# A change to a kernel

A Trainium2 kernel in Tile for eight cores. Each change is traced through the code before it is run; then its result is given, and at the end why.

## The reference

~~~python
import math
import jax, jax.numpy as jnp
from jax import lax
import numpy as np
D_MODEL = 2048
BATCH = 1
SEQ = 256
DEPTH = 1
HEAD_DIM = 128
ATTN_WIDTH = D_MODEL // 2
N_ATTN_HEADS = ATTN_WIDTH // HEAD_DIM
CONV_WIDTH = D_MODEL - ATTN_WIDTH
CONV_K = 3
IN_WIDTH = 3 * ATTN_WIDTH + 3 * CONV_WIDTH
D_FF = ((8 * D_MODEL // 3 + 255) // 256) * 256
N_MOD = 9
Q_BLOCK = 128
FFN_RES = 0.5
EPS = 1e-6
kernel_name = "hymba_stickbreak_shortconv_macaron_adaln"
def rms_norm(h):
    hf = h.astype(jnp.float32)
    hf = hf * lax.rsqrt(jnp.mean(hf * hf, axis=-1, keepdims=True) + EPS)
    return hf.astype(h.dtype)
def rms_norm_gain(h, gain):
    return rms_norm(h) * gain
def modulate(h, shift, scale):
    return h * (1.0 + scale[:, None, :]) + shift[:, None, :]
def swiglu(h, w_gu, w_down):
    gate, up = jnp.split(h @ w_gu, 2, axis=-1)
    return (jax.nn.silu(gate) * up) @ w_down
def stick_breaking_attention(q, k, v):
    seq = q.shape[2]
    inv_sqrt_d = 1.0 / math.sqrt(q.shape[-1])
    qf = q.astype(jnp.float32)
    kf = k.astype(jnp.float32)
    outs = []
    for b in range(seq // Q_BLOCK):
        t0, t1 = b * Q_BLOCK, (b + 1) * Q_BLOCK
        z = jnp.einsum('bhtd,bhsd->bhts', qf[:, :, t0:t1], kf[:, :, :t1]) * inv_sqrt_d
        t_idx = t0 + jnp.arange(Q_BLOCK)[:, None]
        s_idx = jnp.arange(t1)[None, :]
        causal = s_idx < t_idx
        log_fail = jnp.where(causal, jax.nn.log_sigmoid(-z), 0.0)
        log_tail = lax.cumsum(log_fail, axis=3, reverse=True) - log_fail
        a = jnp.where(causal, jnp.exp(jax.nn.log_sigmoid(z) + log_tail), 0.0)
        outs.append(jnp.einsum('bhts,bhsd->bhtd', a.astype(v.dtype), v[:, :, :t1]))
    return jnp.concatenate(outs, axis=2)
def causal_short_conv(u, w):
    ch = u.shape[-1]
    return lax.conv_general_dilated(
        u, w[:, None, :], window_strides=(1,), padding=[(CONV_K - 1, 0)],
        dimension_numbers=('NWC', 'WIO', 'NWC'), feature_group_count=ch)
def hybrid_mixer(h, w_in, q_norm_w, k_norm_w, conv_w, w_out):
    bsz, seq, _ = h.shape
    proj = h @ w_in
    offs = np.cumsum([ATTN_WIDTH, ATTN_WIDTH, ATTN_WIDTH, CONV_WIDTH, CONV_WIDTH])
    q, k, v, gate_b, gate_c, u = jnp.split(proj, list(offs), axis=-1)
    def heads(t):
        return t.reshape(bsz, seq, N_ATTN_HEADS, HEAD_DIM)
    q = rms_norm_gain(heads(q), q_norm_w).transpose(0, 2, 1, 3)
    k = rms_norm_gain(heads(k), k_norm_w).transpose(0, 2, 1, 3)
    v = heads(v).transpose(0, 2, 1, 3)
    attn = stick_breaking_attention(q, k, v).transpose(0, 2, 1, 3).reshape(bsz, seq, ATTN_WIDTH)
    conv = gate_b * causal_short_conv(gate_c * u, conv_w)
    return jnp.concatenate([attn, conv], axis=-1) @ w_out
def setup_float32(seed: int = 0) -> dict:
    key = jax.random.key(0)
    ks = jax.random.split(key, 13)
    f32 = jnp.float32
    def nrm(k, shape, scale):
        return jax.random.normal(k, shape, f32) * scale
    return {
        "x": nrm(ks[0], (BATCH, SEQ, D_MODEL), 1.0),
        "c": nrm(ks[1], (BATCH, D_MODEL), 1.0),
        "w_ada": nrm(ks[2], (DEPTH, D_MODEL, N_MOD * D_MODEL), 0.5 * D_MODEL ** -0.5),
        "b_ada": nrm(ks[3], (DEPTH, N_MOD * D_MODEL), 0.02),
        "w1_gu": nrm(ks[4], (DEPTH, D_MODEL, 2 * D_FF), D_MODEL ** -0.5),
        "w1_down": nrm(ks[5], (DEPTH, D_FF, D_MODEL), D_FF ** -0.5),
        "w_in": nrm(ks[6], (DEPTH, D_MODEL, IN_WIDTH), D_MODEL ** -0.5),
        "q_norm_w": 1.0 + nrm(ks[7], (DEPTH, HEAD_DIM), 0.02),
        "k_norm_w": 1.0 + nrm(ks[8], (DEPTH, HEAD_DIM), 0.02),
        "conv_w": nrm(ks[9], (DEPTH, CONV_K, CONV_WIDTH), CONV_K ** -0.5),
        "w_out": nrm(ks[10], (DEPTH, D_MODEL, D_MODEL), D_MODEL ** -0.5),
        "w2_gu": nrm(ks[11], (DEPTH, D_MODEL, 2 * D_FF), D_MODEL ** -0.5),
        "w2_down": nrm(ks[12], (DEPTH, D_FF, D_MODEL), D_FF ** -0.5),
    }
def reference_float32(x, c, w_ada, b_ada, w1_gu, w1_down, w_in, q_norm_w, k_norm_w,
              conv_w, w_out, w2_gu, w2_down):
    c_act = jax.nn.silu(c)
    for l in range(DEPTH):
        mod = c_act @ w_ada[l] + b_ada[l]
        (sh1, sc1, g1, sh2, sc2, g2, sh3, sc3, g3) = jnp.split(mod, N_MOD, axis=-1)
        h = modulate(rms_norm(x), sh1, sc1)
        x = x + FFN_RES * g1[:, None, :] * swiglu(h, w1_gu[l], w1_down[l])
        h = modulate(rms_norm(x), sh2, sc2)
        x = x + g2[:, None, :] * hybrid_mixer(h, w_in[l], q_norm_w[l], k_norm_w[l], conv_w[l], w_out[l])
        h = modulate(rms_norm(x), sh3, sc3)
        x = x + FFN_RES * g3[:, None, :] * swiglu(h, w2_gu[l], w2_down[l])
    return x
_drawn_inputs = setup_float32
def setup_float32(seed=0):
    import zlib
    import numpy as np
    out = dict(_drawn_inputs(seed))
    spreads = {}
    factors = {'q_norm_w': 28.813, 'k_norm_w': 25.244}
    for name, (base, spread) in spreads.items():
        noise = np.random.default_rng([zlib.crc32(name.encode()), seed]).standard_normal(out[name].shape)
        drawn = base * np.exp(spread * noise) if base else spread * noise
        out[name] = __import__('jax').numpy.asarray(drawn.astype(out[name].dtype))
    for name, factor in factors.items():
        out[name] = (out[name] * factor).astype(out[name].dtype)
    return out
def setup_inputs():
    return {k: jnp.asarray(v).astype(jnp.bfloat16) for k, v in setup_float32(0).items()}
def reference(**inputs):
    out = reference_float32(**{k: v.astype(jnp.float32) for k, v in inputs.items()})
    return jax.tree.map(lambda v: v.astype(jnp.bfloat16), out)
~~~

## The kernel

This version passes the check below.

~~~python
from concourse import mybir, bass
BF = mybir.dt.bfloat16
F32 = mybir.dt.float32
ACT = mybir.ActivationFunctionType
ALU = mybir.AluOpType
ET = mybir.EngineType
EPS = 1e-6
D = 2048
FF = 704
QUEUE = 800000
def input_shard_spec():
    ax = ("core_a", "core_b", "hbm")
    return {"w1_down": (None, ax, None), "w2_down": (None, ax, None), "w_in": (None, None, "core_a")}
def kernel(tc, ins, outs):
    nc = tc.nc
    out = outs[0]
    pid = None
    issued = []
    def dma(out, in_):
        i = nc.sync.dma_start(out=out, in_=in_)
        size = max(out.nbytes(), 1 << 15)
        ahead = 0
        for j, n in reversed(issued):
            ahead += n
            if ahead > QUEUE:
                tc.add_manual_dep(i.ins, j.ins.name, mybir.DependencyInfo(mybir.DependencyClass.Sync, mybir.DependencyReason.DATA), reason="load queue")
                break
        issued.append((i, size))
        return i
    v, s, g, pe = nc.vector, nc.scalar, nc.gpsimd, nc.tensor
    with tc.sbuf_pool(name="sb", bufs=1) as sb, tc.psum_pool(name="pp", bufs=8) as pp:
        def ps(cols=512, dt=F32):
            return pp.tile([128, cols], dt, name="ps", tag="ps")
        def T(shape, dt, name, **kw):
            return sb.tile(shape, dt, name=name, **kw)
        r_ss = [T([128, 8, 2], F32, "r_ss0")] + [T([128, 8, 1], F32, f"r_ss{k}") for k in range(1, 5)]
        bufU = [T([128, 2048], BF, f"bufU{h}") for h in range(2)]
        bufP = [T([128, 2048], BF, f"bufP{h}") for h in range(2)]
        bufH = [T([128, 2064 - 16 * h], BF, f"bufH{h}") for h in range(2)]
        view = lambda b, f: b[:, 0:8 * f].rearrange("p (r f) -> p r f", r=8)
        r_h1 = [view(bufU[i], 256) for i in range(2)]
        r_fin = r_h1
        r_a1 = [view(bufP[h], 256) for h in range(2)]
        r_a2 = r_a1
        r_mx = r_a1
        r_h2 = [view(bufH[h], 258 - 2 * h) for h in range(2)]
        r_h3 = r_h2
        r_ss = [r[:] for r in r_ss]
        recvs = r_ss + [b[:] for b in bufU + bufP + bufH]
        w_gu = T([128, 16, 2, FF], BF, "w_gu")
        w_mx = T([128, 16, 128], BF, "w_mx")
        w_dn = T([128, 6, D], BF, "w_dn")
        w_in = T([128, 16, 768], BF, "w_in")
        w_out = T([128, 16, 256], BF, "w_out")
        ada = {}
        ORDER = [1, 0, 2, 4, 3, 5, 7, 6, 8]
        brow = T([128, 256], BF, "brow")
        xin = T([128, 2, 256], BF, "xin")
        cin = T([128, 16], BF, "cin")
        cw = T([128, 2, 3], BF, "cw")
        sel = T([128, 8], F32, "sel")
        isat = T([128, 1], F32, "isat")
        qkw = T([128, 2], BF, "qkw")
        def load_ada(k):
            m = ORDER[k]
            ada[k] = T([128, 16, 256], BF, f"ada{k}", tag=f"ada{k % 3}")
            for a in range(4):
                dma(out=ada[k][:, 4 * a:4 * a + 4, :], in_=ins["w_ada"][0].rearrange("(p k) n -> p k n", k=16)[:, 4 * a:4 * a + 4, bass.ds(pid * 256 + D * m, 256)])
        def load_gu(w):
            wv = w_gu[:].rearrange("p (r i) h f -> p i r h f", i=2)
            gv = w.rearrange("(r i p) n -> p i r n", p=128, i=2)
            for i in range(2):
                for q in range(4):
                    for hf in range(2):
                        if small:
                            small.pop(0)()
                        dma(out=wv[:, i, 2 * q:2 * q + 2, hf, :], in_=gv[:, i, 2 * q:2 * q + 2, bass.ds(pid * FF + 5632 * hf, FF)])
        def mix_gu():
            for q in range(2):
                for hf in range(2):
                    v.tensor_copy(w_mx[:, 8 * q:8 * q + 8, 64 * hf:64 * hf + 64], w_gu[:, 8 * q:8 * q + 8, hf, 640:704])
        def load_dn(w, c0=0):
            for c in range(c0, 5):
                for e in range(2):
                    dma(out=w_dn[:, c, 1024 * e:1024 * e + 1024], in_=w[128 * c:128 * c + 128, 1024 * e:1024 * e + 1024])
            dma(out=w_dn[64:128, 5, :], in_=w[640:704, :])
        def load_cw(a):
            dma(out=cw[:, a, :], in_=ins["conv_w"][0].rearrange("k n -> n k")[bass.ds((pid & 3) * 256 + 128 * a, 128), :])
        small = [
            lambda: None,
            lambda: None,
            lambda: None,
            lambda: None,
            lambda: load_cw(0),
            lambda: load_cw(1),
            lambda: dma(out=qkw[:, 0:1], in_=ins["q_norm_w"].rearrange("o n -> n o")),
            lambda: dma(out=qkw[:, 1:2], in_=ins["k_norm_w"].rearrange("o n -> n o")),
            lambda: dma(out=isat[:], in_=sel[:, bass.ds(pid, 1)]),
        ]
        v.memset(brow[:], 0.0)
        v.memset(sel[:, 0:4], 1.0)
        v.memset(sel[:, 4:8], 0.0)
        v.memset(w_dn[0:64, 5, :], 0.0)
        for e in range(2):
            dma(out=w_dn[:, 0, 1024 * e:1024 * e + 1024], in_=ins["w1_down"][0, 0:128, 1024 * e:1024 * e + 1024])
        dma(out=cin[:], in_=ins["c"][0].rearrange("(p k) -> p k", k=16))
        pid = nc.sync.partition_id()
        dma(out=xin[:], in_=ins["x"][0].rearrange("(h p) n -> p h n", p=128)[:, :, bass.ds(pid * 256, 256)])
        load_ada(0)
        dma(out=brow[0:9, :], in_=ins["b_ada"][0].rearrange("(m n) -> m n", m=9)[:, bass.ds(pid * 256, 256)])
        load_ada(1)
        load_gu(ins["w1_gu"][0])
        load_dn(ins["w1_down"][0], 1)
        load_ada(2)
        def load_in():
            inv = ins["w_in"][0].rearrange("(k p) n -> p k n", p=128)
            for ty in range(3):
                for a in range(4):
                    dma(out=w_in[:, 4 * a:4 * a + 4, 256 * ty:256 * ty + 256], in_=inv[:, 4 * a:4 * a + 4, bass.ds((pid & 3) * 256 + 1024 * ty, 256)])
        def load_out():
            for a in range(4):
                dma(out=w_out[:, 4 * a:4 * a + 4, :], in_=ins["w_out"][0].rearrange("(k p) n -> p k n", p=128)[:, 4 * a:4 * a + 4, bass.ds(pid * 256, 256)])
        ident = T([128, 128], BF, "ident")
        identF = T([128, 128], F32, "identF")
        oneD = T([128, 128], BF, "oneD")
        onesF = T([128, 128], F32, "onesF")
        ones1 = T([128, 1], BF, "ones1")
        nhalf = T([128, 4], F32, "nhalf")
        maskM = T([128, 128], BF, "maskM")
        zer = T([128, 257], F32, "zer")
        s.preload_act_table(ACT.Silu)
        g.memset(identF[:], 0.0)
        g.affine_select(out=identF[:], in_=identF[:], compare_op=ALU.not_equal, fill=1.0, base=0, pattern=[[-1, 128]], channel_multiplier=1)
        g.memset(maskM[:], 0.0)
        g.affine_select(out=maskM[:], in_=maskM[:], compare_op=ALU.is_gt, fill=-1e30, base=0, pattern=[[-1, 128]], channel_multiplier=1)
        v.tensor_copy(ident[:], identF[:])
        v.memset(onesF[:], 1.0)
        v.memset(ones1[:], 1.0)
        v.memset(oneD[:], 1.0 / 128)
        v.memset(nhalf[:], -0.5)
        v.memset(zer[:], 0.0)
        v.memset(zer[:, 0:1], 1.0)
        with tc.collective(replica_groups=[list(range(8))], shared_outs=recvs, sems=24) as cc:
            semi = [0]
            def bcast(dst, src, a2a=False):
                sem = cc.sems[semi[0]]
                semi[0] += 1
                kw = dict(rearrange="R p S f -> S p R f") if a2a else dict(repeat="R p f -> S p R f")
                n = cc.remote_dma_broadcast_einops(dst, src[:], remote_sem=sem, **kw)
                return lambda: cc.wait_inc(sem, n, acquire=[dst])
            with tc.manual_schedule(engines={ET.PE, ET.SP, ET.Activation, ET.DVE, ET.Pool}):
                body(nc, tc, ins, out, locals())
def body(nc, tc, ins, out, L):
    v, s, g, pe = nc.vector, nc.scalar, nc.gpsimd, nc.tensor
    T, ps, bcast = L["T"], L["ps"], L["bcast"]
    ident, identF, oneD, onesF, ones1, nhalf, maskM, zer = (L[k] for k in ("ident", "identF", "oneD", "onesF", "ones1", "nhalf", "maskM", "zer"))
    w_gu, w_mx, w_dn, w_in, w_out, ada, ORDER, brow = (L[k] for k in ("w_gu", "w_mx", "w_dn", "w_in", "w_out", "ada", "ORDER", "brow"))
    xin, cin, cw, qkw, isat = (L[k] for k in ("xin", "cin", "cw", "qkw", "isat"))
    r_ss, r_h1, r_a1, r_h2, r_mx, r_h3, r_a2, r_fin = (L[k] for k in ("r_ss", "r_h1", "r_a1", "r_h2", "r_mx", "r_h3", "r_a2", "r_fin"))
    mm = pe.matmul
    load_ada, load_in, load_out, load_gu, load_dn = (L[k] for k in ("load_ada", "load_in", "load_out", "load_gu", "load_dn"))
    mix_gu = L["mix_gu"]
    cact = T([128, 16], BF, "cact")
    s.activation(cact[:], cin[:], ACT.Silu)
    def warm(n):
        p = ps()
        for _ in range(n):
            mm(p[:], lhsT=oneD[:], rhs=oneD[:].unsqueeze(1).to_broadcast([128, 4, 128]), start=True, stop=True)
    mod = {}
    def mods(k):
        m = ORDER[k]
        p = ps(2)
        for i in range(2):
            for kk in range(16):
                mm(p[:, i:i + 1], lhsT=ada[k][:, kk, 128 * i:128 * i + 128], rhs=cact[:, kk:kk + 1], start=(kk == 0), stop=False)
            mm(p[:, i:i + 1], lhsT=brow[:, 128 * i:128 * i + 128], rhs=ident[:, m:m + 1], start=False, stop=True)
        t = T([128, 2], F32, f"mod{m}")
        if m in (1, 4, 7):
            v.tensor_scalar(t[:], p[:], 1.0, None, ALU.add)
        elif m in (2, 8):
            v.tensor_scalar(t[:], p[:], 0.5, None, ALU.mult)
        else:
            v.tensor_copy(t[:], p[:])
        mod[m] = t
    X0 = T([128, 2, 256], F32, "X0", tag="Xa")
    X1 = T([128, 2, 256], F32, "X1")
    pt = ps(512, BF)
    for i in range(2):
        for h in range(2):
            pe.transpose(pt[:, 256 * i + 128 * h:256 * i + 128 * h + 128], xin[:, h, 128 * i:128 * i + 128], ident[:])
    v.tensor_copy(X0[:].rearrange("p i t -> p (i t)"), pt[:])
    def ssq_sq(k, X, halves):
        t0, t1 = 128 * halves[0], 128 * halves[-1] + 128
        sq = T([128, 2, t1 - t0], BF, f"sq{k}", tag="sq", bufs=1)
        s.activation(sq[:], X[:, :, t0:t1], ACT.Square, scale=D ** -0.5)
        return sq
    def ssq_mm(k, sq):
        n = sq.shape[-1] // 128
        p = ps(2)
        for a in range(n):
            for i in range(2):
                mm(p[:, a:a + 1], lhsT=sq[:, i, 128 * a:128 * a + 128], rhs=ones1[:], start=(i == 0), stop=(i == 1))
        ss = T([128, n], F32, f"ss{k}")
        v.tensor_scalar(ss[:], p[:, 0:n], EPS / 8, None, ALU.add)
        return bcast(r_ss[k], ss)
    def norm_recv(k, wait, n):
        wait()
        ms = T([128, n], F32, f"ms{k}")
        v.tensor_reduce(ms[:], r_ss[k].rearrange("p r n -> p n r"), mybir.AxisListType.X, ALU.add)
        r = T([128, n], F32, f"r{k}")
        g.tensor_tensor(r[:], ms[:], nhalf[:, 0:n], ALU.pow)
        p = ps(256)
        for a in range(n):
            dg = T([128, 128], F32, f"dg{k}_{a}", tag=f"dg{a}")
            v.tensor_scalar(dg[:], identF[:], r[:, a:a + 1], None, ALU.mult)
            mm(p[:, 128 * a:128 * a + 128], lhsT=onesF[:], rhs=dg[:], start=True, stop=True)
        return p
    def norm_bc(k, wait):
        p = norm_recv(k, wait, 1)
        rs = T([128, 128], F32, f"rs{k}", tag=f"rs{(k - 1) % 2}")
        s.activation(rs[:], p[:, 0:128], ACT.Copy)
        return rs
    def h_send(k, h, X, sc, sh, dst):
        n = 129 - h
        hb = T([128, 2, n], BF, f"hb{k}")
        if h == 0:
            v.tensor_copy(hb[:, :, 128:129], sh[:].rearrange("p (i o) -> p i o", o=1))
        s.activation(hb[:, 0, 0:128], X[:, 0, 128 * h:128 * h + 128], ACT.Copy, scale=sc[:, 0:1])
        v.tensor_scalar(hb[:, 1, 0:128], X[:, 1, 128 * h:128 * h + 128], sc[:, 1:2], None, ALU.mult)
        return bcast(dst, hb[:].rearrange("p i t -> p (i t)"))
    def hk(buf, h, kc):
        n = 129 - h
        return buf[h][:, kc // 2, n * (kc % 2):n * (kc % 2) + n]
    w = ssq_mm(0, ssq_sq(0, X0, [0, 1]))
    mods(0)
    load_ada(3)
    R = norm_recv(0, w, 2)
    xr = T([128, 2, 256], F32, "xr", tag="P")
    for i in range(2):
        v.tensor_tensor(xr[:, i, :], X0[:, i, :], R[:], ALU.mult)
    mods(1)
    load_ada(4)
    load_in()
    hb1 = T([128, 2, 256], BF, "hb1")
    s.activation(hb1[:, 0, :], xr[:, 0, :], ACT.Identity, scale=mod[1][:, 0:1], bias=mod[0][:, 0:1])
    v.tensor_scalar(hb1[:, 1, :], xr[:, 1, :], mod[1][:, 1:2], mod[0][:, 1:2], ALU.mult, ALU.add)
    h1w = [bcast(r_h1[i], hb1[:, i, :]) for i in range(2)]
    pg = [ps() for _ in range(6)]
    warm(8)
    for i in range(2):
        h1w[i]()
        for r in range(8):
            kc = 2 * r + i
            rhs = r_h1[i][:, r, :]
            last = kc == 15
            for c in range(5):
                for hf in range(2):
                    mm(pg[c][:, 256 * hf:256 * hf + 256], lhsT=w_gu[:, kc, hf, 128 * c:128 * c + 128], rhs=rhs,
                       start=(kc == 0 and hf == 0), stop=last, skip_group_check=True)
    mix_gu()
    for kc in range(16):
        mm(pg[5][:, 0:256], lhsT=w_mx[:, kc, :], rhs=r_h1[kc % 2][:, kc // 2, :], start=(kc == 0), stop=(kc == 15))
    act = T([128, 6, 256], BF, "act")
    v.memset(act[0:64, 5, :], 0.0)
    def glu(gp, up, dst, lo=0, src_lo=None):
        n = dst.shape[-1]
        sg = T([128, 256], F32, "sg", tag="sg", bufs=2)
        s.activation(sg[lo:128, 0:n], gp, ACT.Silu)
        v.tensor_tensor(dst, sg[lo:128, 0:n], up, ALU.mult)
    for c in range(5):
        glu(pg[c][:, 0:256], pg[c][:, 256:512], act[:, c, :])
    glu(pg[5][0:64, 0:256], pg[5][64:128, 0:256], act[64:128, 5, :], lo=64)
    load_out()
    dsrc = [T([128, 8, 256], BF, f"dsrc{h}") for h in range(2)]
    def down_q(h, q):
        p = ps()
        for b in range(4):
            kc = 4 * q + b
            for c in range(6):
                mm(p[:, 128 * b:128 * b + 128], lhsT=w_dn[:, c, 128 * kc:128 * kc + 128], rhs=act[:, c, 128 * h:128 * h + 128], start=(c == 0), stop=(c == 5))
        o = dsrc[h][:, 2 * q:2 * q + 2, :].rearrange("p s f -> p (s f)")
        if q % 2:
            s.activation(o, p[:], ACT.Copy)
        else:
            v.tensor_copy(o, p[:])
    def sum8(recv, wait):
        wait()
        p = ps(256)
        for r in range(8):
            mm(p[:], lhsT=ident[:], rhs=recv[:, r, :], start=(r == 0), stop=(r == 7))
        return p
    def resid(X, p, gain, Xp, h):
        for i in range(2):
            v.scalar_tensor_tensor(X[:, i, 128 * h:128 * h + 128], p[:, 128 * i:128 * i + 128], gain[:, i:i + 1], Xp[:, i, 128 * h:128 * h + 128], ALU.mult, ALU.add)
    s.preload_act_table(ACT.Sigmoid)
    h2w, ssw = [None, None], [None, None]
    def mid(h, w):
        p = sum8(r_a1[h], w)
        resid(X1, p, mod[2], X0, h)
    def pay(h):
        h2w[h] = h_send(1 + h, h, X1, mod[4], mod[3], r_h2[h])
        st[h]["sq"] = ssq_sq(1 + h, X1, [h])
    def mid2(h):
        ssw[h] = ssq_mm(1 + h, st[h]["sq"])
    cvg = T([128, 1], F32, "cvg")
    g.tensor_scalar(cvg[:], isat[:], -1.0, 1.0, ALU.mult, ALU.add)
    cwf = T([128, 2, 3], F32, "cwf")
    g.tensor_scalar(cwf[:], cw[:], cvg[:], None, ALU.mult)
    qkf = T([128, 1], F32, "qkf")
    g.tensor_tensor(qkf[:], qkw[:, 0:1], qkw[:, 1:2], ALU.mult)
    g.tensor_scalar(qkf[:], qkf[:], 128 ** -0.5, -1.0, ALU.mult, ALU.add)
    g.tensor_scalar(qkf[:], qkf[:], isat[:], 1.0, ALU.mult, ALU.add)
    cu = T([128, 2, 258], BF, "cu")
    g.memset(cu[:, :, 0:2], 0.0)
    cdiag = T([128, 3, 2, 128], BF, "cdiag")
    for k in range(3):
        for a in range(2):
            v.tensor_scalar(cdiag[:, k, a, :], ident[:], cwf[:, a, k:k + 1], None, ALU.mult)
    kT = T([128, 2, 256], BF, "kT")
    vS = T([128, 2, 256], BF, "vS")
    p_ = T([128, 2, 258], F32, "p_")
    P = T([128, 2, 258], F32, "P")
    shw = T([128, 3, 2], F32, "shw")
    shq = T([128, 2], F32, "shq")
    st = [dict(), dict()]
    def proj(h, slot, blocks=(0, 1)):
        if slot == 0:
            h2w[h]()
        n = 129 - h
        if 0 in blocks:
            st[h][slot] = ps()
        p = st[h][slot]
        for a in blocks:
            for kc in range(16):
                mm(p[:, n * a:n * a + n], lhsT=w_in[:, kc, 256 * slot + 128 * a:256 * slot + 128 * a + 128], rhs=hk(r_h2, h, kc), start=(kc == 0), stop=(kc == 15))
    def ev(h, slot):
        d = st[h]
        n = 129 - h
        pv = d[slot][:, 0:2 * n].rearrange("p (a t) -> p a t", a=2)
        if h == 0:
            v.tensor_copy(shw[:, slot, :].rearrange("p (a o) -> p a o", o=1), pv[:, :, 128:129])
            if slot == 0:
                v.tensor_scalar(shq[:], shw[:, 0, :], qkf[:], None, ALU.mult)
        t = T([128, 2, 128], F32, f"t{h}{slot}", tag=f"t{slot}")
        v.tensor_tensor(t[:], pv[:, :, 0:128], d["R"][:].unsqueeze(1).to_broadcast([128, 2, 128]), ALU.mult)
        if slot == 0:
            qT = T([128, 2, 128], BF, f"qT{h}")
            sq = T([128, 2, 128], BF, f"sqq{h}", tag="sqq")
            for a in range(2):
                s.activation(sq[:, a, :], t[:, a, :], ACT.Square, bias=shw[:, 0, a:a + 1])
            for a in range(2):
                s.activation(qT[:, a, :], t[:, a, :], ACT.Identity, scale=qkf[:], bias=shq[:, a:a + 1])
            d.update(qT=qT, sqq=sq)
        elif slot == 1:
            kk = T([128, 2, 128], F32, f"kk{h}", tag="kk")
            sq = T([128, 2, 128], BF, f"sqk{h}", tag="sqk")
            for a in range(2):
                s.activation(sq[:, a, :], t[:, a, :], ACT.Square, bias=shw[:, 1, a:a + 1])
            for a in range(2):
                v.tensor_scalar(kk[:, a, :], t[:, a, :], shw[:, 1, a:a + 1], None, ALU.add)
            d.update(kk=kk, sqk=sq)
        else:
            vT = T([128, 2, 128], BF, f"vT{h}")
            for a in range(2):
                s.activation(vT[:, a, :], t[:, a, :], ACT.Identity, bias=shw[:, 2, a:a + 1])
            d.update(vT=vT)
            v.tensor_tensor(cu[:, :, 2 + 128 * h:130 + 128 * h], d["kk"][:], vT[:], ALU.mult)
    def qn1(h):
        d = st[h]
        p = ps(4)
        for e, sq in enumerate((d["sqq"], d["sqk"])):
            for a in range(2):
                mm(p[:, 2 * e + a:2 * e + a + 1], lhsT=sq[:, a, :], rhs=oneD[:, 0:1], start=True, stop=True)
        ms = T([128, 4], F32, f"msk{h}")
        v.tensor_scalar(ms[:], p[:, 0:4], EPS, None, ALU.add)
        rq = T([128, 6], F32, f"rq{h}")
        g.tensor_tensor(rq[:, 0:4], ms[:], nhalf[:, 0:4], ALU.pow)
        g.tensor_scalar(rq[:, 4:6], rq[:, 0:2], -1.0, None, ALU.mult)
        d.update(rq=rq)
    def qn2(h):
        d = st[h]
        p = ps(256)
        for a in range(2):
            dg = T([128, 128], F32, f"dgk{h}{a}", tag=f"dg{a}")
            v.tensor_scalar(dg[:], identF[:], d["rq"][:, 2 + a:3 + a], None, ALU.mult)
            mm(p[:, 128 * a:128 * a + 128], lhsT=onesF[:], rhs=dg[:], start=True, stop=True)
        v.tensor_tensor(kT[:, :, 128 * h:128 * h + 128], d["kk"][:], p[:].rearrange("p (a t) -> p a t", a=2), ALU.mult)
    def vtr(h):
        d = st[h]
        p = ps(256, BF)
        for a in range(2):
            pe.transpose(p[:, 128 * a:128 * a + 128], d["vT"][:, a, :], ident[:])
        s.activation(vS[:, :, 128 * h:128 * h + 128], p[:].rearrange("p (a t) -> p a t", a=2), ACT.Copy)
    def zz(h):
        d = st[h]
        N = 128 * (h + 1)
        z = ps()
        sg = T([128, 2, 256], F32, f"sz{h}", tag="sz")
        at = T([128, 2, 256], BF, f"at{h}", tag="at")
        g.memset(p_[:, :, N:N + 1], 0.0)
        for a in range(2):
            mm(z[:, 256 * a + N - 128:256 * a + N], lhsT=ident[:], rhs=maskM[:], start=(a == 0), stop=False, skip_group_check=True)
            mm(z[:, 256 * a:256 * a + N], lhsT=d["qT"][:, a, :], rhs=kT[:, a, 0:N], start=False, stop=True, skip_group_check=True)
        for a in range(2):
            zv = z[:, 256 * a:256 * a + N]
            s.activation(p_[:, a, 0:N], zv, ACT.Sigmoid, scale=d["rq"][:, 4 + a:5 + a])
            s.activation(sg[:, a, 0:N], zv, ACT.Sigmoid, scale=d["rq"][:, a:a + 1])
            v.tensor_tensor_scan(P[:, a, 1:N + 1][:, ::-1], p_[:, a, 1:N + 1][:, ::-1], zer[:, 0:N], 0.0, ALU.mult, ALU.add)
            v.tensor_tensor(at[:, a, 0:N], sg[:, a, 0:N], P[:, a, 1:N + 1], ALU.mult)
        d.update(at=at)
    def conv(h):
        d = st[h]
        p = ps(256)
        for a in range(2):
            for k in range(3):
                mm(p[:, 128 * a:128 * a + 128], lhsT=cdiag[:, k, a, :], rhs=cu[:, a, k + 128 * h:k + 128 + 128 * h], start=(k == 0), stop=(k == 2))
        y = T([128, 256], F32, f"y{h}", tag="y")
        v.tensor_tensor(y[:], p[:], d["qT"][:].rearrange("p a t -> p (a t)"), ALU.mult)
        d.update(y=y)
    def aT(h):
        d = st[h]
        pa = ps(512, BF)
        for a in range(2):
            for b in range(h + 1):
                pe.transpose(pa[:, 256 * a + 128 * b:256 * a + 128 * b + 128], d["at"][:, a, 128 * b:128 * b + 128], ident[:])
        t_ = T([128, 2, 256], BF, f"aT{h}", tag="aT")
        N = 128 * (h + 1)
        pv = pa[:].rearrange("p (a s) -> p a s", a=2)
        s.activation(t_[:, 0, 0:N], pv[:, 0, 0:N], ACT.Copy)
        v.tensor_copy(t_[:, 1, 0:N], pv[:, 1, 0:N])
        d.update(aT=t_)
    def av(h):
        d = st[h]
        po = ps(256)
        for a in range(2):
            for b in range(h + 1):
                mm(po[:, 128 * a:128 * a + 128], lhsT=vS[:, a, 128 * b:128 * b + 128], rhs=d["aT"][:, a, 128 * b:128 * b + 128], start=(b == 0), stop=(b == h))
        ob = T([128, 256], BF, f"ob{h}")
        v.scalar_tensor_tensor(ob[:], po[:], isat[:], d["y"][:], ALU.mult, ALU.add)
        d["w"] = bcast(r_mx[h], ob)
    h3w, ss3 = [None, None], [None, None]
    X2 = T([128, 2, 256], F32, "X2", tag="Xa")
    def outp(h):
        st[h]["w"]()
        p = ps(256)
        for i in range(2):
            for kc in range(16):
                mm(p[:, 128 * i:128 * i + 128], lhsT=w_out[:, kc, 128 * i:128 * i + 128], rhs=r_mx[h][:, kc // 2, 128 * (kc % 2):128 * (kc % 2) + 128], start=(kc == 0), stop=(kc == 15))
        resid(X2, p, mod[5], X1, h)
        h3w[h] = h_send(3 + h, h, X2, mod[7], mod[6], r_h3[h])
        st[h]["sq3"] = ssq_sq(3 + h, X2, [h])
    def outp2(h):
        ss3[h] = ssq_mm(3 + h, st[h]["sq3"])
    for q in range(4):
        down_q(0, q)
    wA = bcast(r_a1[0], dsrc[0], a2a=True)
    mods(2)
    load_ada(5)
    down_q(1, 0)
    down_q(1, 1)
    mods(3)
    load_ada(6)
    mid(0, wA)
    mods(4)
    load_ada(7)
    load_gu(ins["w2_gu"][0])
    pay(0)
    down_q(1, 2)
    down_q(1, 3)
    wB = bcast(r_a1[1], dsrc[1], a2a=True)
    mid2(0)
    proj(0, 0)
    st[0]["R"] = norm_bc(1, ssw[0])
    mid(1, wB)
    pay(1)
    ev(0, 0)
    proj(0, 1)
    mid2(1)
    ev(0, 1)
    proj(0, 2)
    qn1(0)
    ev(0, 2)
    proj(1, 0)
    vtr(0)
    qn2(0)
    proj(1, 1, (0,))
    st[1]["R"] = norm_bc(2, ssw[1])
    ev(1, 0)
    zz(0)
    conv(0)
    proj(1, 1, (1,))
    ev(1, 1)
    proj(1, 2, (0,))
    aT(0)
    qn1(1)
    proj(1, 2, (1,))
    av(0)
    ev(1, 2)
    mods(5)
    load_ada(8)
    load_dn(ins["w2_down"][0])
    qn2(1)
    vtr(1)
    mods(6)
    zz(1)
    s.preload_act_table(ACT.Silu)
    conv(1)
    mods(7)
    outp(0)
    aT(1)
    outp2(0)
    av(1)
    act2 = act
    shg = T([128, 11], F32, "shg")
    late = T([128, 6144], F32, "late", tag="w_in")
    pgs = [None, None]
    rs3 = [None, None]
    def blk(h, j):
        n, per = 129 - h, 3 + h
        return pgs[h][j // per], n * (j % per)
    def up2(h, ki):
        kc = 2 * (ki % 8) + ki // 8
        n = 129 - h
        if ki == 0:
            h3w[h]()
            pgs[h] = [ps() for _ in range(4 - h)]
        for j in range(10):
            p, o = blk(h, j)
            mm(p[:, o:o + n], lhsT=w_gu[:, kc, j % 2, 128 * (j // 2):128 * (j // 2) + 128], rhs=hk(r_h3, h, kc),
               start=(ki == 0 and o == 0), stop=(ki == 15), skip_group_check=True)
    def up2_mix(h):
        n = 129 - h
        p, o = blk(h, 10)
        for kc in range(16):
            mm(p[:, o:o + n], lhsT=w_mx[:, kc, :], rhs=hk(r_h3, h, kc), start=(kc == 0 and o == 0), stop=(kc == 15), skip_group_check=True)
    def glu2(h):
        n, per = 129 - h, 3 + h
        rs = rs3[h]
        tt = late[:, 1536 * h:1536 * h + 1408].rearrange("p (j t) -> p j t", t=128)
        done = 0
        for q in range(4 - h):
            m = min(per, 11 - per * q)
            pv = pgs[h][q][:, 0:n * m].rearrange("p (j t) -> p j t", t=n)
            if h == 0:
                v.tensor_copy(shg[:, per * q:per * q + m].rearrange("p (j o) -> p j o", o=1), pv[:, :, 128:129])
            v.tensor_tensor(tt[:, per * q:per * q + m, :], pv[:, :, 0:128], rs[:].unsqueeze(1).to_broadcast([128, m, 128]), ALU.mult)
            while done < 6 and (2 * done + 1 if done < 5 else 10) < per * q + m:
                c = done
                done += 1
                jg, ju = (2 * c, 2 * c + 1) if c < 5 else (10, 10)
                lo = 0 if c < 5 else 64
                hi = 128 if c < 5 else 64
                sg = T([128, 256], F32, "sg", tag="sg", bufs=2)
                s.activation(sg[lo:128, 0:128], tt[0:hi, jg, :], ACT.Silu, bias=shg[0:hi, jg:jg + 1])
                v.scalar_tensor_tensor(act2[lo:128, c, 128 * h:128 * h + 128], tt[lo:128, ju, :], shg[lo:128, ju:ju + 1], sg[lo:128, 0:128], ALU.add, ALU.mult)
    LAG = 4
    for k in range(16 + LAG):
        if k < 16:
            up2(0, k)
        if k == 1:
            outp(1)
            rs3[0] = norm_bc(3, ss3[0])
            outp2(1)
        if k >= LAG:
            up2(1, k - LAG)
        if k == 10:
            rs3[1] = norm_bc(4, ss3[1])
        if k == 15:
            mix_gu()
            up2_mix(0)
            glu2(0)
    up2_mix(1)
    glu2(1)
    mods(8)
    pG = ps(256)
    for i in range(2):
        dg = T([128, 128], F32, f"dgg{i}", tag=f"dg{i}")
        v.tensor_scalar(dg[:], identF[:], mod[8][:, i:i + 1], None, ALU.mult)
        mm(pG[:, 128 * i:128 * i + 128], lhsT=onesF[:], rhs=dg[:], start=True, stop=True)
    G3 = late[:, 3072:3328]
    s.activation(G3, pG[:], ACT.Copy)
    X2t = late[:, 4096:4608].rearrange("p (h f) -> p h f", h=2)
    for h in range(2):
        px = ps(256)
        for i in range(2):
            mm(px[:, 128 * i:128 * i + 128], lhsT=X2[:, i, 128 * h:128 * h + 128], rhs=identF[:], start=True, stop=True)
        s.activation(X2t[:, h, :], px[:], ACT.Copy)
    pd = [None, None]
    for c in (0, 1, 2, 3, 4, 5):
        for h in range(2):
            if c == 0:
                pd[h] = [ps() for _ in range(4)]
            for n in range(4):
                mm(pd[h][n][:], lhsT=act2[:, c, 128 * h:128 * h + 128], rhs=w_dn[:, c, 512 * n:512 * n + 512], start=(c == 0), stop=(c == 5))
    dw = []
    for h in range(2):
        for n in range(4):
            o = dsrc[h][:, 2 * n:2 * n + 2, :].rearrange("p s f -> p (s f)")
            if n % 2:
                s.activation(o, pd[h][n][:], ACT.Copy)
            else:
                v.tensor_copy(o, pd[h][n][:])
        dw.append(bcast(r_a2[h], dsrc[h], a2a=True))
    fw = []
    for h in range(2):
        p = sum8(r_a2[h], dw[h])
        t = late[:, 3328 + 256 * h:3584 + 256 * h]
        v.tensor_tensor(t, p[:], G3, ALU.mult)
        fo = T([128, 256], BF, f"fo{h}")
        v.tensor_tensor(fo[:], t, X2t[:, h, :], ALU.add)
        fw.append(bcast(r_fin[h], fo))
    for h in range(2):
        fw[h]()
        nc.sync.dma_start(out=out[0, 128 * h:128 * h + 128, :], in_=r_fin[h].rearrange("p r f -> p (r f)"))
~~~

## The check

Each version is built for the chip and then run in the instruction-level simulator with its race detector on. The run must end, and the outputs must be finite and agree with the reference within bounds. A version can fail by a data race, a semaphore race, a deadlock, NaN or inf, wrong values, a read of memory that it has not written, or a refusal by the build. The simulator fills memory that was never written with NaN and refuses most reads of bytes that still belong to an earlier tile. Tile gives a tile its slot at its first write; tiles of one tag take their slots in the order in which the code first writes them, while other ready work may be reordered; a deadlock over slots is found when the kernel is built.

## Change 1, to the kernel above

~~~diff
--- before.py
+++ after.py
@@ -33,17 +33,17 @@
             return pp.tile([128, cols], dt, name="ps", tag="ps")
         def T(shape, dt, name, **kw):
             return sb.tile(shape, dt, name=name, **kw)
-        r_ss = [T([128, 8, 2], F32, "r_ss0")] + [T([128, 8, 1], F32, f"r_ss{k}") for k in range(1, 5)]
+        r_ss = [T([128, 8, 2], F32, "r_ss0")]
         bufU = [T([128, 2048], BF, f"bufU{h}") for h in range(2)]
         bufP = [T([128, 2048], BF, f"bufP{h}") for h in range(2)]
-        bufH = [T([128, 2064 - 16 * h], BF, f"bufH{h}") for h in range(2)]
+        bufH = [T([128, 2080 - 16 * h], BF, f"bufH{h}") for h in range(2)]
         view = lambda b, f: b[:, 0:8 * f].rearrange("p (r f) -> p r f", r=8)
         r_h1 = [view(bufU[i], 256) for i in range(2)]
         r_fin = r_h1
         r_a1 = [view(bufP[h], 256) for h in range(2)]
         r_a2 = r_a1
         r_mx = r_a1
-        r_h2 = [view(bufH[h], 258 - 2 * h) for h in range(2)]
+        r_h2 = [view(bufH[h], 260 - 2 * h) for h in range(2)]
         r_h3 = r_h2
         r_ss = [r[:] for r in r_ss]
         recvs = r_ss + [b[:] for b in bufU + bufP + bufH]
@@ -194,19 +194,17 @@
         sq = T([128, 2, t1 - t0], BF, f"sq{k}", tag="sq", bufs=1)
         s.activation(sq[:], X[:, :, t0:t1], ACT.Square, scale=D ** -0.5)
         return sq
-    def ssq_mm(k, sq):
+    def ssq_mm(sq, dst):
         n = sq.shape[-1] // 128
         p = ps(2)
         for a in range(n):
             for i in range(2):
                 mm(p[:, a:a + 1], lhsT=sq[:, i, 128 * a:128 * a + 128], rhs=ones1[:], start=(i == 0), stop=(i == 1))
-        ss = T([128, n], F32, f"ss{k}")
-        v.tensor_scalar(ss[:], p[:, 0:n], EPS / 8, None, ALU.add)
-        return bcast(r_ss[k], ss)
-    def norm_recv(k, wait, n):
-        wait()
+        v.tensor_scalar(dst, p[:, 0:n], EPS / 8, None, ALU.add)
+    def norm_recv(k, src):
+        n = src.shape[-1]
         ms = T([128, n], F32, f"ms{k}")
-        v.tensor_reduce(ms[:], r_ss[k].rearrange("p r n -> p n r"), mybir.AxisListType.X, ALU.add)
+        v.tensor_reduce(ms[:], src.rearrange("p r n -> p n r"), mybir.AxisListType.X, ALU.add)
         r = T([128, n], F32, f"r{k}")
         g.tensor_tensor(r[:], ms[:], nhalf[:, 0:n], ALU.pow)
         p = ps(256)
@@ -215,26 +213,34 @@
             v.tensor_scalar(dg[:], identF[:], r[:, a:a + 1], None, ALU.mult)
             mm(p[:, 128 * a:128 * a + 128], lhsT=onesF[:], rhs=dg[:], start=True, stop=True)
         return p
-    def norm_bc(k, wait):
-        p = norm_recv(k, wait, 1)
+    def norm_bc(k, h):
+        p = norm_recv(k, r_h2[h][:, :, 258 - 2 * h:260 - 2 * h].bitcast(F32))
         rs = T([128, 128], F32, f"rs{k}", tag=f"rs{(k - 1) % 2}")
         s.activation(rs[:], p[:, 0:128], ACT.Copy)
         return rs
-    def h_send(k, h, X, sc, sh, dst):
+    def h_send(k, h, X, sc, sh, dst, fill=lambda: None):
         n = 129 - h
-        hb = T([128, 2, n], BF, f"hb{k}")
+        hb = T([128, 2 * n + 2], BF, f"hb{k}", tag=f"hb{h}")
+        hv = hb[:, 0:2 * n].rearrange("p (i t) -> p i t", i=2)
+        x = X[:, :, 128 * h:128 * h + 128]
+        sq = ssq_sq(k, X, [h])
         if h == 0:
-            v.tensor_copy(hb[:, :, 128:129], sh[:].rearrange("p (i o) -> p i o", o=1))
-        s.activation(hb[:, 0, 0:128], X[:, 0, 128 * h:128 * h + 128], ACT.Copy, scale=sc[:, 0:1])
-        v.tensor_scalar(hb[:, 1, 0:128], X[:, 1, 128 * h:128 * h + 128], sc[:, 1:2], None, ALU.mult)
-        return bcast(dst, hb[:].rearrange("p i t -> p (i t)"))
+            v.tensor_copy(hv[:, :, 128:129], sh[:].rearrange("p (i o) -> p i o", o=1))
+        s.activation(hv[:, 0, 0:128], x[:, 0, :], ACT.Copy, scale=sc[:, 0:1])
+        v.tensor_scalar(hv[:, 1, 0:128], x[:, 1, :], sc[:, 1:2], None, ALU.mult)
+        fill()
+        ssq_mm(sq, hb[:, 2 * n:2 * n + 2].bitcast(F32))
+        return bcast(dst, hb)
     def hk(buf, h, kc):
         n = 129 - h
         return buf[h][:, kc // 2, n * (kc % 2):n * (kc % 2) + n]
-    w = ssq_mm(0, ssq_sq(0, X0, [0, 1]))
+    ss0 = T([128, 2], F32, "ss0")
+    ssq_mm(ssq_sq(0, X0, [0, 1]), ss0[:])
+    w = bcast(r_ss[0], ss0)
     mods(0)
     load_ada(3)
-    R = norm_recv(0, w, 2)
+    w()
+    R = norm_recv(0, r_ss[0])
     xr = T([128, 2, 256], F32, "xr", tag="P")
     for i in range(2):
         v.tensor_tensor(xr[:, i, :], X0[:, i, :], R[:], ALU.mult)
@@ -297,11 +303,8 @@
     def mid(h, w):
         p = sum8(r_a1[h], w)
         resid(X1, p, mod[2], X0, h)
-    def pay(h):
-        h2w[h] = h_send(1 + h, h, X1, mod[4], mod[3], r_h2[h])
-        st[h]["sq"] = ssq_sq(1 + h, X1, [h])
-    def mid2(h):
-        ssw[h] = ssq_mm(1 + h, st[h]["sq"])
+    def pay(h, fill=lambda: None):
+        h2w[h] = h_send(1 + h, h, X1, mod[4], mod[3], r_h2[h], fill)
     cvg = T([128, 1], F32, "cvg")
     g.tensor_scalar(cvg[:], isat[:], -1.0, 1.0, ALU.mult, ALU.add)
     cwf = T([128, 2, 3], F32, "cwf")
@@ -440,17 +443,14 @@
         d["w"] = bcast(r_mx[h], ob)
     h3w, ss3 = [None, None], [None, None]
     X2 = T([128, 2, 256], F32, "X2", tag="Xa")
-    def outp(h):
+    def outp(h, fill=lambda: None):
         st[h]["w"]()
         p = ps(256)
         for i in range(2):
             for kc in range(16):
                 mm(p[:, 128 * i:128 * i + 128], lhsT=w_out[:, kc, 128 * i:128 * i + 128], rhs=r_mx[h][:, kc // 2, 128 * (kc % 2):128 * (kc % 2) + 128], start=(kc == 0), stop=(kc == 15))
         resid(X2, p, mod[5], X1, h)
-        h3w[h] = h_send(3 + h, h, X2, mod[7], mod[6], r_h3[h])
-        st[h]["sq3"] = ssq_sq(3 + h, X2, [h])
-    def outp2(h):
-        ss3[h] = ssq_mm(3 + h, st[h]["sq3"])
+        h3w[h] = h_send(3 + h, h, X2, mod[7], mod[6], r_h3[h], fill)
     for q in range(4):
         down_q(0, q)
     wA = bcast(r_a1[0], dsrc[0], a2a=True)
@@ -464,27 +464,23 @@
     mods(4)
     load_ada(7)
     load_gu(ins["w2_gu"][0])
-    pay(0)
-    down_q(1, 2)
+    pay(0, lambda: down_q(1, 2))
     down_q(1, 3)
     wB = bcast(r_a1[1], dsrc[1], a2a=True)
-    mid2(0)
     proj(0, 0)
-    st[0]["R"] = norm_bc(1, ssw[0])
+    st[0]["R"] = norm_bc(1, 0)
+    ev(0, 0)
     mid(1, wB)
-    pay(1)
-    ev(0, 0)
-    proj(0, 1)
-    mid2(1)
+    pay(1, lambda: proj(0, 1))
     ev(0, 1)
     proj(0, 2)
     qn1(0)
     ev(0, 2)
     proj(1, 0)
+    st[1]["R"] = norm_bc(2, 1)
+    qn2(0)
     vtr(0)
-    qn2(0)
     proj(1, 1, (0,))
-    st[1]["R"] = norm_bc(2, ssw[1])
     ev(1, 0)
     zz(0)
     conv(0)
@@ -492,24 +488,21 @@
     ev(1, 1)
     proj(1, 2, (0,))
     aT(0)
+    proj(1, 2, (1,))
     qn1(1)
-    proj(1, 2, (1,))
     av(0)
     ev(1, 2)
     mods(5)
     load_ada(8)
     load_dn(ins["w2_down"][0])
+    mods(6)
+    mods(7)
     qn2(1)
     vtr(1)
-    mods(6)
     zz(1)
     s.preload_act_table(ACT.Silu)
     conv(1)
-    mods(7)
-    outp(0)
-    aT(1)
-    outp2(0)
-    av(1)
+    outp(0, lambda: (aT(1), av(1)))
     act2 = act
     shg = T([128, 11], F32, "shg")
     late = T([128, 6144], F32, "late", tag="w_in")
@@ -558,48 +551,45 @@
         if k < 16:
             up2(0, k)
         if k == 1:
+            rs3[0] = norm_bc(3, 0)
             outp(1)
-            rs3[0] = norm_bc(3, ss3[0])
-            outp2(1)
         if k >= LAG:
             up2(1, k - LAG)
         if k == 10:
-            rs3[1] = norm_bc(4, ss3[1])
+            rs3[1] = norm_bc(4, 1)
+        if k == 11:
+            mods(8)
+            pG = ps(256)
+            for i in range(2):
+                dg = T([128, 128], F32, f"dgg{i}", tag=f"dg{i}")
+                v.tensor_scalar(dg[:], identF[:], mod[8][:, i:i + 1], None, ALU.mult)
+                mm(pG[:, 128 * i:128 * i + 128], lhsT=onesF[:], rhs=dg[:], start=True, stop=True)
+            G3 = late[:, 3072:3328]
+            s.activation(G3, pG[:], ACT.Copy)
+            X2t = late[:, 4096:4608].rearrange("p (h f) -> p h f", h=2)
+            for h in range(2):
+                px = ps(256)
+                for i in range(2):
+                    mm(px[:, 128 * i:128 * i + 128], lhsT=X2[:, i, 128 * h:128 * h + 128], rhs=identF[:], start=True, stop=True)
+                s.activation(X2t[:, h, :], px[:], ACT.Copy)
         if k == 15:
             mix_gu()
             up2_mix(0)
             glu2(0)
     up2_mix(1)
     glu2(1)
-    mods(8)
-    pG = ps(256)
-    for i in range(2):
-        dg = T([128, 128], F32, f"dgg{i}", tag=f"dg{i}")
-        v.tensor_scalar(dg[:], identF[:], mod[8][:, i:i + 1], None, ALU.mult)
-        mm(pG[:, 128 * i:128 * i + 128], lhsT=onesF[:], rhs=dg[:], start=True, stop=True)
-    G3 = late[:, 3072:3328]
-    s.activation(G3, pG[:], ACT.Copy)
-    X2t = late[:, 4096:4608].rearrange("p (h f) -> p h f", h=2)
-    for h in range(2):
-        px = ps(256)
-        for i in range(2):
-            mm(px[:, 128 * i:128 * i + 128], lhsT=X2[:, i, 128 * h:128 * h + 128], rhs=identF[:], start=True, stop=True)
-        s.activation(X2t[:, h, :], px[:], ACT.Copy)
-    pd = [None, None]
-    for c in (0, 1, 2, 3, 4, 5):
-        for h in range(2):
-            if c == 0:
-                pd[h] = [ps() for _ in range(4)]
-            for n in range(4):
-                mm(pd[h][n][:], lhsT=act2[:, c, 128 * h:128 * h + 128], rhs=w_dn[:, c, 512 * n:512 * n + 512], start=(c == 0), stop=(c == 5))
     dw = []
     for h in range(2):
+        pd = [ps() for _ in range(4)]
+        for c in range(6):
+            for n in range(4):
+                mm(pd[n][:], lhsT=act2[:, c, 128 * h:128 * h + 128], rhs=w_dn[:, c, 512 * n:512 * n + 512], start=(c == 0), stop=(c == 5))
         for n in range(4):
             o = dsrc[h][:, 2 * n:2 * n + 2, :].rearrange("p s f -> p (s f)")
             if n % 2:
-                s.activation(o, pd[h][n][:], ACT.Copy)
+                s.activation(o, pd[n][:], ACT.Copy)
             else:
-                v.tensor_copy(o, pd[h][n][:])
+                v.tensor_copy(o, pd[n][:])
         dw.append(bcast(r_a2[h], dsrc[h], a2a=True))
     fw = []
     for h in range(2):
~~~

### Trace

**Step 1, the hunks.**
- r_ss keeps only index 0. bufH grows to 2080 and 2064 columns. The r_h2 views become 260 and 258 wide.
- `ssq_mm(sq, dst)` writes into dst and no longer sends. `norm_recv(k, src)` no longer waits.
- `norm_bc` reads the last two bf16 columns of r_h2 as fp32. `h_send` has tag `hb{h}`, a tail and a `fill`. The k=0 send is spelled out.
- `pay` and `outp` take fills; mid2 and outp2 go.
- The schedule moves: ev(0,0) before mid(1), qn2(0) before vtr(0), mods(6) and mods(7) earlier, aT(1) and av(1) inside outp(0).
- In the loop, norm_bc(3) precedes outp(1), and mods(8), pG, G3 and X2t move to k == 11. The last down projection runs one half at a time.

**Step 2, shapes and bytes of the payload.** For h=0, n=129, so hb is 2·129+2 = 260 columns, hv covers 0:258 and the sum covers 258:260. For h=1, n=128: 258 columns, tail 256:258. The views are 260-2h, that is 260 and 258; 8·260 = 2080 and 8·258 = 2064 match bufH exactly. `norm_bc` takes `258 - 2 * h:260 - 2 * h`: 258:260 and 256:258, the same columns. `hk` reads n·(kc%2) to at most 2n, so no matmul touches the tail.

The fp32 view needs 4-byte starts. The rows are 520 and 516 bytes, the tail offsets 516 and 512, and the partition rows 4160 and 4128 bytes; all divide by 4. The Trainium skill's SBUF page asks for a start at a multiple of the accessed element size, so the operands are legal. The view becomes [128, 8, 1], n = `src.shape[-1]` = 1, and the reduce gives [128, 1]. For k=0, r_ss[0] is [128, 8, 2] and n = 2.

**Step 3, is every sent byte written?** For h=0, columns 128 and 257 come from the sh copy, 0:128 from ScalarE, 129:257 from VectorE, 258:260 from `ssq_mm`. For h=1 the two halves fill 0:256 and the tail follows. `return bcast(dst, hb)` comes after all of them. Nothing stays unwritten.

**Step 4, can a low half of the fp32 sum look like a bf16 NaN?** It can: its exponent bits are arbitrary. It travels by remote DMA and is next read as fp32 by tensor_reduce. No arithmetic reads it as bf16 in these lines. Whether the simulator inspects DMA payloads by dtype is not printed; this stays a small doubt.

**Step 5, the dropped waits.** norm_bc(1,0) follows proj(0,0), whose slot 0 calls `h2w[h]()`. norm_bc(2,1) follows proj(1,0), which calls h2w[1]. norm_bc(3,0) at k=1 follows up2(0,0), which calls h3w[0]. norm_bc(4,1) at k=10 follows up2(1,0) at k=4, which calls h3w[1]. Each wait acquires the whole view, tail included. The sends now number 1+2+2+2+2+2+2+2 = 15, within 24 semaphores, each used once.

**Step 6, can a peer overwrite bufH while its tail or body is read?** A core sends h3[0] only after `st[h]["w"]()` in outp(0), which needs every core's ob(0). That ob depends on y, thus on qT, t and R, which come from the reduce over the tail; it also depends on aT and vS, and vS on proj(0,2). So both readers of r_h2[0] are behind each peer's ob(0) by data. For h=1 the chain is the same through ob(1) and outp(1). The overwrite is ordered.

**Step 7, bufP.** r_mx[1] is now sent from inside outp(0). It needs h2[1] from every core, sent after mid(1) read r_a1[1]. r_a2 leaves after up2 and glu2 needed every h3, each sent after outp read r_mx. bufP is ordered too.

**Step 8, tag sharing.** `hb0` serves k=1 and k=3; `hb1` serves k=2 and k=4, and possibly the earlier tile named hb1 (1024 bytes). Is the earlier source still being sent? Before k=3 writes, this core has received every ob(0), each built from this core's k=1 payload; so that payload has landed. The same holds for k=2 against k=4. The first hb1 is older still, since r_a1 data from every core needed it. No cycle follows, as each release lies earlier in program order.

`sq` has one slot, written before the fill and read after it. down_q, proj, aT and av allocate no `sq`. sqq and sqk are other tags.

**Step 9, moved work in the middle.** ev(0,0) needs R from norm_bc(1,0), one line above. kk0 is read by ev(0,2) and qn2(0), both before ev(1,1) rewrites that slot. sqq0 is read in qn1(0) before ev(1,0). qn1(1) follows ev(1,1), so it has both squares. y0 is read by av(0) before conv(1). aT(1) has at from zz(1), and av(1) has y1 and vS from vtr(1). mods(6) and mods(7) use ada6 and ada7, loaded after mods(3) and mods(4) freed their slots; mod[7] and mod[6] exist before outp(0).

**Step 10, PSUM slots against eight.** In the middle, the proj tiles plus short ones stay at about four. In the loop, pgs[0] takes 4 at k=0; at k=1 the norm, outp and ssq tiles are each read before pgs[1] is needed. At k=4 pgs[1] adds 3, making 7. At k=10 norm_bc(4) takes the eighth, and ScalarE's copy into rs releases it. At k=11 the eighth passes in turn through mods(8)'s p, pG, px for h=0 and px for h=1; each is read by VectorE or ScalarE before the next in code. No reader stands behind a later allocation, so no cycle forms. After glu2(0) four are free; pd of h=0 takes 4 with pgs[1]'s 3, and pd of h=1 fits once glu2(1) has read. sum8 waits for copies that precede it.

**Step 11, k == 11 inputs.** ada8 was loaded after mods(5) freed tag ada2. X2 half 1 was written by outp(1) at k=1. `late` shares w_in's slot; w_in's last reader is proj(1,2,(1,)). G3 at 3072:3328 and X2t at 4096:4608 miss glu2's 0:1408 and 1536:2944. dg0 and dg1 have been consumed by earlier matmuls.

**Step 12, last projection.** Four banks, start at c=0 and stop at c=5 in each; every output is one full bank, so no clear hits another group. The sums keep their terms.

**Step 13, forecast.** No fault was found. The riskiest new access is the unguarded reduce over the r_h2 tail, closed by `h2w[h]()` and `h3w[h]()` ahead of it and by ob's dependence on R. Space shrinks overall. The remaining doubt is how the builder takes the bitcast slices and how NaN-like halves are treated. A pass is expected.

Verdict before the run: it passes the check (chance of passing: 80 in 100).

### Result

The version produced NaN or inf.

~~~text
concourse.bass_interp.WorkerFailure: Worker process crashed during simulation: 6 (exit code 1)
Worker 6 raised bass_rust.NonfiniteError: hb1_899 has 1 nan elements, 0.0030048076923076925%
~~~

## Trying a fix

Step 4's doubt about a NaN-like low half is the fault. 1 NaN at 0.0030048% means 33280 = 128·260 elements: `hb1` of `h_send` for k=1, read as bf16. The tail must hold finite bf16 numbers; a high and a residual part keep its precision for every k.

~~~diff
--- before.py
+++ after.py
@@ -202,10 +202,12 @@
                 mm(p[:, a:a + 1], lhsT=sq[:, i, 128 * a:128 * a + 128], rhs=ones1[:], start=(i == 0), stop=(i == 1))
         v.tensor_scalar(dst, p[:, 0:n], EPS / 8, None, ALU.add)
-    def norm_recv(k, src):
-        n = src.shape[-1]
-        ms = T([128, n], F32, f"ms{k}")
+    def norm_recv(k, src, n):
+        m = src.shape[-1]
+        ms = T([128, m], F32, f"ms{k}")
         v.tensor_reduce(ms[:], src.rearrange("p r n -> p n r"), mybir.AxisListType.X, ALU.add)
+        if n < m:
+            v.tensor_tensor(ms[:, 0:1], ms[:, 0:1], ms[:, 1:2], ALU.add)
         r = T([128, n], F32, f"r{k}")
-        g.tensor_tensor(r[:], ms[:], nhalf[:, 0:n], ALU.pow)
+        g.tensor_tensor(r[:], ms[:, 0:n], nhalf[:, 0:n], ALU.pow)
         p = ps(256)
         for a in range(n):
@@ -215,5 +217,5 @@
         return p
     def norm_bc(k, h):
-        p = norm_recv(k, r_h2[h][:, :, 258 - 2 * h:260 - 2 * h].bitcast(F32))
+        p = norm_recv(k, r_h2[h][:, :, 258 - 2 * h:260 - 2 * h], 1)
         rs = T([128, 128], F32, f"rs{k}", tag=f"rs{(k - 1) % 2}")
         s.activation(rs[:], p[:, 0:128], ACT.Copy)
@@ -230,5 +232,8 @@
         v.tensor_scalar(hv[:, 1, 0:128], x[:, 1, :], sc[:, 1:2], None, ALU.mult)
         fill()
-        ssq_mm(sq, hb[:, 2 * n:2 * n + 2].bitcast(F32))
+        ss = T([128, 1], F32, f"ss{k}")
+        ssq_mm(sq, ss[:])
+        v.tensor_copy(hb[:, 2 * n:2 * n + 1], ss[:])
+        v.tensor_scalar(hb[:, 2 * n + 1:2 * n + 2], hb[:, 2 * n:2 * n + 1], -1.0, ss[:], ALU.mult, ALU.add)
         return bcast(dst, hb)
     def hk(buf, h, kc):
@@ -241,5 +246,5 @@
     load_ada(3)
     w()
-    R = norm_recv(0, r_ss[0])
+    R = norm_recv(0, r_ss[0], 2)
     xr = T([128, 2, 256], F32, "xr", tag="P")
     for i in range(2):
~~~

Both tail columns become converted finite bf16 numbers, and their sum keeps about 16 significant bits. The receiver sums each column over eight cores in fp32 and adds the two. Payload sizes, waits and the data order of steps 5 and 6 stay. Four 4-byte tiles per partition are added. The remaining risks are the immediate-then-pointer scalars and a later ordering fault that the crash hid; both look small. Chance of passing: 86 in 100.

The patched version passed the check.

The passing run confirms that no NaN or inf is left and that the rounded sum plus remainder is accurate enough; it was not run on a chip. The patch removes the halves that this checker refuses by no longer writing an fp32 bit pattern into the bf16 tile, and it adds no `wait_inc`; no fault of the chip is shown by the failing run. It gives up the tail's full fp32 precision. "for every k" is too wide: the patch splits k = 1 to 4, while k = 0 still sends fp32 `ss0`. No hunk was tested alone.

## Why change 1 failed

The deciding rule is that finiteness is judged in the dtype of the view through which an operand is read, here bf16, and the message's element count agrees with it. Before the change the sums travelled in their own F32 tiles `ss{k}`, so no half of one was ever judged as bf16.

On a chip the bytes would likely arrive intact: the Trainium skill's DMA page calls the default descriptor op a memcpy, and the failing code reads the tail back only as fp32.

The trace in hindsight. Step 4 asked the right question and misjudged it: "No arithmetic reads it as bf16 in these lines", left as "a small doubt". The quoted sentence is true, but a check for NaN need not wait for bf16 arithmetic, and `hb` is declared BF and handed whole to `bcast(dst, hb)`.

The count was open before the run. There are 128 low halves per payload, and with evenly spread bits 1 in 256 has all exponent bits set. Over eight cores and four sends that is 32 payloads and about 16 hits expected, nearly all of them NaNs and the rest infinities. The event is near certain if the dtype is looked at, which step 13's "remaining doubt" named but did not count. Step 13 also picked the wrong line as "the riskiest new access": the reduce over the tail was properly ordered.

These numbers recount correctly: 260 and 258 columns, 15 sends within 24 semaphores, and at most eight PSUM tiles in the loop. Step 10 slips once: after `glu2(0)` only the three tiles of `pgs[1]` are held, so five slots are free and not four; its conclusion stands. Steps 5 to 7 on waits and overwrites hold, and the patched version keeps those waits and the order of the sends.

To carry over. When a change packs fp32 values by bitcast into a bf16 tile that is then sent, count how many low halves would decode as bf16 NaN or infinity, since this checker judges each read in the dtype of its view, and the send reads the tile through `src[:]`, with no bitcast, as bf16.
